# Differential attention and convolution mixer, routed experts, gated embedding output

A Trainium2 kernel in Tile, and a series of changes to it. Each change is traced through the code, then its result is given.

The kernel runs a mixer, causal attention, a merge with routing, 32 experts with two choices per token, and a final gated embedding stage over 2048 tokens. Most large matmuls split fp32 operands into a high and a low F32R part and add three products in PSUM; `split` uses ScalarE for the high part and usually VectorE for the low one. In `merge` and `moe`, weights arrive as units of [128, 1024]: `unit` loads an `eraw` tile and writes an `ewh` and an `ewl` tile, all from rotating slots. `moe` fixes each engine's order in a `manual_schedule` block, where `pull` brings in units ahead of `U` and `DN`, and `rest` handles blocks that the plan does not cover. Data dependencies and slot releases, tracked by the scheduler, order most of the rest.

## The inputs

The reference program's inputs, by name, type and shape:

~~~text
x: float32 [1, 2048, 1024]
p: float32 [1, 1, 2048, 256]
norm_mix: float32 [1, 1024]
w_in: float32 [1, 1024, 4608]
b_conv_in: float32 [1, 1024]
b_gate: float32 [1, 2048]
q_norm: float32 [1, 2, 64]
k_norm: float32 [1, 2, 64]
lambda_q1: float32 [1, 64]
lambda_k1: float32 [1, 64]
lambda_q2: float32 [1, 64]
lambda_k2: float32 [1, 64]
subln: float32 [1, 128]
w_attn_out: float32 [1, 512, 1024]
conv_w: float32 [1, 31, 512]
conv_b: float32 [1, 512]
conv_ln_g: float32 [1, 512]
conv_ln_b: float32 [1, 512]
w_conv_out: float32 [1, 512, 1024]
b_conv_out: float32 [1, 1024]
w_o: float32 [1, 1024, 1024]
norm_ffn: float32 [1, 1024]
w_router_group: float32 [1, 1024, 4]
b_router_group: float32 [1, 4]
w_router_expert: float32 [1, 1024, 32]
b_router_expert: float32 [1, 32]
w1: float32 [1, 32, 1024, 512]
w3: float32 [1, 32, 1024, 512]
w2: float32 [1, 32, 512, 1024]
norm_ple: float32 [1, 1024]
w_ple_gate: float32 [1, 1024, 1024]
b_ple_gate: float32 [1, 1024]
w_ple_proj: float32 [1, 256, 1024]
~~~

## The kernel

This version passes the check below. Parts that the changes do not touch are left out, as marked.

~~~python
import math
from contextlib import ExitStack
import numpy as np
import concourse.bass as bass
import concourse.tile as tile
from concourse import mybir
F32 = mybir.dt.float32
F32R = mybir.dt.float32r
BF16 = mybir.dt.bfloat16
I32 = mybir.dt.int32
AF = mybir.ActivationFunctionType
ALU = mybir.AluOpType
AX = mybir.AxisListType
PSUM = bass.MemoryType.PSUM
DRAM = bass.MemoryType.DRAM
P = 128
S = 2048
D = 1024
NT = S // P
NK = D // P
H = 4
HD = 64
C = 512
CW = 31
EPS = 1e-6
LAM_INIT = 0.8 - 0.6 * math.exp(0.0)
NE = 32
NG = 4
EPG = 8
FF = 512
HALF = 1024
HT = HALF // P
NBLK = S // P
GATES_LATE = 12
PR_BUFS = 11
QK_AFTER = 10
LN_AFTER = (4, 9)
LOGITS_AFTER = 2
MERGE_W = (2, 5)
AHEAD = 5
EARLY = 4
MOE_W = (8, 14)
PADS = 64
U_POOL = (2, 1)
FEW = 64
FULL, PART = P, FEW
PLAN = [[FULL, FULL], [FULL, FULL, PART]] + [[FULL, FULL]] * 3 + [[FULL, PART]] * 11 + [[FULL]] * 9 + [[PART]] * 7
SLOTS = [PLAN[s // 2 if s % 2 == 0 else NE - 1 - s // 2] for s in range(NE)]
ATTN_PSUM = (4, 1, 2, 1)
COMMON = 2
GATE_LO = "gpsimd"
AT_ENG = "scalar"
LATE_FIRST = 0
LEAD = (2, 200)
UNIT_US = 1.17
SLACK = 1.5
PV = {}
# ... lines 58 to 64 left out
NPV = _o
def f32(ap):
    return ap.bitcast(F32)
def halves(x):
    return [x[:, :1024], x[:, 1024:]]
class K:
    def __init__(self, tc, A, out, stop=None):
        self.tc, self.nc, self.A, self.out = tc, tc.nc, A, out
        self.stop = stop
    def split(self, hi, lo, x, lo_eng=None):
        nc = self.nc
        nc.scalar.activation(hi, x, AF.Copy)
        (lo_eng or nc.vector).tensor_tensor(lo, x, f32(hi), ALU.subtract)
    def mm3(self, ps, lh, ll, rh, rl, start, stop):
        nc = self.nc
        nc.tensor.matmul(ps, lh, rh, start=start, stop=False)
        nc.tensor.matmul(ps, lh, rl, start=False, stop=False)
        nc.tensor.matmul(ps, ll, rh, start=False, stop=stop)
    def pv(self, name, j=0, n=1):
        a = PV[name][0] + j
        return self.pvt[:, a : a + n]
    def build(self):
        tc, nc = self.tc, self.nc
        with ExitStack() as ctx:
            cp = ctx.enter_context(tc.tile_pool(name="const", bufs=1, reuse_waits="tile"))
            self.dr = ctx.enter_context(tc.tile_pool(name="scratch", bufs=1, space=DRAM, reuse_waits="tile"))
            self.consts(cp)
            dr = self.dr
            self.QH = dr.tile([H, P, S], F32R, name="QH")
            self.QL = dr.tile([H, P, S], F32R, name="QL")
            self.KH = dr.tile([H, P, S], F32R, name="KH")
            self.KL = dr.tile([H, P, S], F32R, name="KL")
            self.V = dr.tile([H, P, NT, 2, P], F32R, name="V")
            self.G = dr.tile([16, P, S], F32, name="G")
            self.AT = dr.tile([4, P, S], F32, name="AT")
            self.HD = dr.tile([S, D], F32, name="HD")
            self.T = dr.tile([S + PADS, D], F32, name="T")
            self.PJ = dr.tile([S // 2, D], F32, name="PJ")
            self.Y = dr.tile([2 * (S + PADS), D], F32, name="Y")
            self.ctx = ctx
            self.CT = dr.tile([4, P, S], F32, name="CT")
            with ExitStack() as uctx:
                self.up = uctx.enter_context(tc.tile_pool(name="u", bufs=1, reuse_waits="tile"))
# ... lines 108 to 113 left out
    def keep(self):
        cp = self.ctx.enter_context(self.tc.tile_pool(name="keep", bufs=1, reuse_waits="tile"))
        self.gl = cp.tile([P, NT, NG], F32, name="gl")
        self.nc.vector.memset(self.base, 0.0)
        self.dst = cp.tile([P, NBLK * NE], I32, name="dst")
        self.idx = cp.tile([P, NBLK * NE], I32, name="idx")
        self.slots = cp.tile([1, 3, NE], I32, name="slots")
        self.over = cp.tile([1, 1], I32, name="over")
        self.xp = self.ctx.enter_context(self.tc.tile_pool(name="xp", bufs=2, reuse_waits="tile"))
    def consts(self, cp):
        nc, A = self.nc, self.A
        cst = cp.tile([P, 4, P], F32, name="cst")
        self.pvt = cp.tile([P, NPV], F32, name="pvt")
        self.bc = cp.tile([P, 36 + 4 * HD], F32, name="bc")
        self.tokm = cp.tile([P, 2 * NT + 1], F32, name="tokm")
        self.maskb = cp.tile([P, P], BF16, name="maskb")
        self.identb = cp.tile([P, P], BF16, name="identb")
        self.trib = cp.tile([P, P], BF16, name="trib")
# ... lines 132 to 137 left out
        self.onesb = cp.tile([P, P], BF16, name="onesb")
        nc.vector.memset(self.onesb, 1.0)
        self.st = cp.tile([P, H, NT], F32, name="st")
        self.neglam = cp.tile([P, 1], F32, name="neglam")
        self.s0 = cp.tile([P, H, NT], F32, name="s0")
        self.ones1 = cp.tile([P, 1], F32, name="ones1")
        nc.vector.memset(self.ones1, 1.0)
        self.eps = cp.tile([P, 1], F32, name="eps")
        nc.vector.memset(self.eps, EPS)
        self.qg8 = cp.tile([P, 1], F32, name="qg8")
        nc.scalar.activation(self.neglam, self.ones1, AF.Sqrt)
        def late():
            nc.sync.dma_start(cst, A["cst"])
            nc.sync.dma_start(self.pvt, A["pv"])
            for to, i in ((self.maskb, 1), (self.identb, 0), (self.trib, 2)):
                nc.vector.tensor_copy(to, cst[:, i, :])
            nc.vector.tensor_scalar_mul(self.qg8, self.pv("qg"), 1.0 / math.sqrt(HD))
            nc.vector.memset(self.zero, 0.0)
            nc.gpsimd.dma_start(self.bc, A["bc"])
            nc.gpsimd.dma_start(self.tokm, A["tokm"])
        self.late_consts = late
    def rstd(self, pool, ss, shape, n, tag, bufs=None):
        nc = self.nc
        std = pool.tile(shape, F32, name=tag + "_std", tag=tag + "_std", bufs=bufs)
        nc.scalar.activation(std, ss, AF.Sqrt, bias=self.eps, scale=1.0 / n)
        nc.vector.reciprocal(std, std)
        return std
    def mix(self):
        tc, nc, A = self.tc, self.nc, self.A
        with ExitStack() as ctx:
            sp = ctx.enter_context(tc.tile_pool(name="sp", bufs=2, reuse_waits="tile"))
            cvp = ctx.enter_context(tc.tile_pool(name="cv", bufs=1, reuse_waits="tile"))
            wp = ctx.enter_context(tc.tile_pool(name="w", bufs=4, reuse_waits="tile"))
            px = ctx.enter_context(tc.tile_pool(name="px", bufs=4, space=PSUM, reuse_waits="tile"))
            pp = ctx.enter_context(tc.tile_pool(name="pp", bufs=4, space=PSUM, reuse_waits="tile"))
            self.sp, self.pp, self.px, self.cvp, self.gp = sp, pp, px, cvp, cvp
            self.avg512 = cvp.tile([P, P], F32, name="avg512")
            nc.vector.memset(self.avg512, 1.0 / C)
            self.halo = cvp.tile([P, 4, CW - 1], F32, name="halo")
            def gate_weights(j):
                tiles = [wp.tile([P, 4, 384], dt, name=n, tag=n, bufs=b) for n, dt, b in (("wraw", F32, 2), ("wh", F32R, 4), ("wl", F32R, 4))]
                return self.gate_weights(j, [t.rearrange("p a b -> p (a b)")[:, :1024] for t in tiles])
            def weights(src, cols, parts=(0, 1), lo_eng=None):
                hs, ls = [], []
                for q in parts:
                    raw = wp.tile([P, 4, 384], F32, name="wraw", tag="wraw", bufs=2)[:, :, :cols]
                    nc.sync.dma_start(raw, src[q])
                    wh = wp.tile([P, 4, 384], F32R, name="wh", tag="wh")[:, :, :cols]
                    wl = wp.tile([P, 4, 384], F32R, name="wl", tag="wl")[:, :, :cols]
                    self.split(wh, wl, raw, lo_eng)
                    hs += [wh[:, i, :] for i in range(4)]
                    ls += [wl[:, i, :] for i in range(4)]
                return hs, ls
            steps = [("u", 0, 0), ("u", 0, 1)]
            for hf in range(2):
# ... lines 193 to 195 left out
                if hf == 0:
                    last = [[("gate", hf, j, (n,)) for j in range(ng - 3, ng)] for n in range(2)]
                    gates = gates[:-3] + last[0] + [("u", 1, 0)] + last[1] + [("u", 1, 1)]
                    per = [3, 3, 3, len(gates) - 9]
# ... lines 200 to 215 left out
            for i, st in enumerate(steps):
                if st[0] == "u":
                    raw, also = None, ()
                    if i == 0:
                        co = cvp.tile([P, 4, HALF], F32, name="co", tag="co")
# ... lines 221 to 233 left out
                if kind == "conv" and j == 0:
                    u, nu = nu, ([[] for _ in range(NK)], [[] for _ in range(NK)])
                    if hf:
                        co = cvp.tile([P, 4, HALF], F32, name="co", tag="co")
# ... lines 238 to 256 left out
    def lam(self):
        nc, sp = self.nc, self.sp
        pr = sp.tile([P, 2, HD], F32, name="lampr", tag="sq")
        lam2 = sp.tile([P, 2], F32, name="lam2", tag="ss")
# ... lines 261 to 266 left out
    def after(self, us, f):
        self.todo.append([us, f])
    def tick(self, us):
        for x in self.todo:
            x[0] -= us
        due = [x for x in self.todo if x[0] <= 0]
        self.todo = [x for x in self.todo if x[0] > 0]
        for _, f in due:
            f()
    def flush(self):
        while self.todo:
            self.tick(1000)
    def pump(self, n):
        for f in self.taps[:n]:
            f()
        self.taps = self.taps[n:]
    def mix_u(self, t0, n, raw=None, also=()):
        nc, A, sp, px = self.nc, self.A, self.sp, self.px
        uh, ul = ([self.up.tile([P, 512], F32R, name=f"{x}{k}{n}", tag=f"{x}{k}{n}") for k in range(NK)] for x in ("uh", "ul"))
        a = t0 + n * 512
        src = A["xT"].rearrange("(k p) t -> p k t", p=P)
        ss = sp.tile([P, 4], F32, name="ss", tag="ss")
        for t in range(4):
            xt = sp.tile([P, D], F32, name="xt", tag=("qk", "vt")[t % 2])
# ... lines 291 to 295 left out
        for i in range(4):
            if also and i % 2 == 0:
                also[1 + i // 2]()
            x = raw[i] if raw else sp.tile([P, 2, 512], F32, name="xT", tag=("qk", "vt")[i % 2])
# ... lines 300 to 302 left out
        R = px.tile([P, 512], F32, name="R", tag="px")
# ... lines 304 to 309 left out
    def channel_major(self, w, u, c, n):
        ps = self.pp.tile([P, 512], F32, name="ps", tag="ps")
        cs = slice(c * P, (c + 1) * P)
        for k in range(NK):
            self.mm3(ps, w[0][k][:, cs], w[1][k][:, cs], u[0][k][n], u[1][k][n], k == 0, k == NK - 1)
        self.tick(5.2)
        return ps
    def mix_conv(self, j, t0, w, u, co):
        nc, sp = self.nc, self.sp
        cb = sp.tile([P, CW - 1 + HALF], F32, name="cb", tag="cb", bufs=3)
# ... lines 320 to 323 left out
        for n in range(2):
            pg = self.channel_major(w, u, 1, n)
            pa = self.channel_major(w, u, 0, n)
            sg = self.gp.tile([P, 512], F32, name="sg", tag="sg", bufs=4)
# ... lines 328 to 335 left out
        def tap(i):
            wi = self.pvt[:, cw + i : cw + i + 1]
            if i == 0:
                nc.vector.tensor_scalar(acc, cb[:, 0:HALF], wi, self.pv("conv_b", j), ALU.mult, ALU.add)
            else:
                nc.vector.scalar_tensor_tensor(acc, cb[:, i : i + HALF], wi, acc, ALU.mult, ALU.add)
        self.taps += [lambda i=i: tap(i) for i in range(CW)]
    def gate_weights(self, j, tiles, lo_eng=None):
        raw, wh, wl = tiles
        self.nc.sync.dma_start(raw, self.A["wg"][j])
        self.split(wh, wl, raw, lo_eng)
        return [[x[:, k * P : (k + 1) * P] for k in range(NK)] for x in (wh, wl)]
    def mix_gate(self, j, t0, w, u, ns=(0, 1)):
        nc, sp = self.nc, self.sp
        for n in ns:
            ps = self.channel_major(w, u, 0, n)
            sg = self.gp.tile([P, 512], F32, name="sg", tag="sg", bufs=4)
            nc.scalar.activation(sg, ps, AF.Identity, bias=self.pv("b_gate", j))
            nc.gpsimd.dma_start(self.G[j, :, t0 + n * 512 : t0 + (n + 1) * 512], sg)
            self.pump(3)
    def mix_head(self, h, t0, w, u):
        nc, sp, px = self.nc, self.sp, self.px
        (wh, wl), (uh, ul) = w, u
        for g in range(2):
            qk = sp.tile([P, 4, 256], F32, name="qk", tag="qk")
            ss = sp.tile([P, 4, 4], F32, name="qkss", tag="qkss")
            vt = sp.tile([P, 4, 2, P], F32R, name="vt", tag="vt")
            for i in range(4):
                ps = self.pp.tile([P, 512], F32, name="ps", tag="ps")[:, :384]
# ... lines 365 to 369 left out
                sq = sp.tile([P, 256], F32, name="sq", tag="sq")
# ... lines 371 to 378 left out
            qn = sp.tile([P, 4, 256], F32, name="qn", tag="qn", bufs=1)
# ... lines 380 to 386 left out
    def mix_qk(self, h, qn, c0):
        nc, sp, px = self.nc, self.sp, self.px
        tq = px.tile([P, 512], F32, name="tq", tag="px")
        tk = px.tile([P, 512], F32, name="tk", tag="px")
# ... lines 391 to 394 left out
        for ps, gain, DH, DL in ((tq, self.qg8, self.QH, self.QL), (tk, self.pv("kg"), self.KH, self.KL)):
            hi = sp.tile([P, 512], F32R, name="qhi", tag="qhi")
            lo = sp.tile([P, 512], F32R, name="qlo", tag="qlo")
# ... lines 398 to 401 left out
    def mix_ln(self, co, t0, n):
        nc, gp, px = self.nc, self.gp, self.px
        c = [co[:, j, n * 512 : (n + 1) * 512] for j in range(4)]
        def total(parts):
            acc = gp.tile([P, 512], F32, name="lnacc", tag="lnacc", bufs=2)
            nc.gpsimd.tensor_tensor(acc, parts(0), parts(1), ALU.add)
            for j in (2, 3):
                nc.gpsimd.tensor_tensor(acc, acc, parts(j), ALU.add)
            return acc
        def mean(x):
            ps = px.tile([P, 512], F32, name="lnps", tag="px")
            nc.tensor.matmul(ps, self.avg512, x, start=True, stop=True)
            return ps
        def centre():
            m = mean(sums)
            def square(j):
                nc.vector.tensor_tensor(c[j], c[j], m, ALU.subtract)
                sq = gp.tile([P, 512], F32, name="lnsq", tag="lnsq", bufs=2)
                nc.scalar.activation(sq, c[j], AF.Square)
                return sq
            sq = total(square)
            self.after(LN_AFTER[1], lambda: scale(sq))
        def scale(sq):
            r = self.rstd(gp, mean(sq), [P, 512], 1.0, "ln", 1)
            for j in range(4):
                nc.vector.tensor_tensor(c[j], c[j], r, ALU.mult)
                nc.scalar.activation(c[j], c[j], AF.Silu, bias=self.pv("ln_b", j), scale=self.pv("ln_g", j))
                nc.gpsimd.dma_start(self.CT[j, :, t0 + n * 512 : t0 + (n + 1) * 512], c[j])
        sums = total(lambda j: c[j])
        self.after(LN_AFTER[0] + n * 5, centre)
    def attn(self):
        tc, nc = self.tc, self.nc
        with ExitStack() as ctx:
            kp = ctx.enter_context(tc.tile_pool(name="kv", bufs=2, reuse_waits="tile"))
            sp = ctx.enter_context(tc.tile_pool(name="asp", bufs=2, reuse_waits="tile"))
            self.pS = ctx.enter_context(tc.tile_pool(name="pS", bufs=ATTN_PSUM[0], space=PSUM, reuse_waits="tile"))
            self.pO = ctx.enter_context(tc.tile_pool(name="pO", bufs=ATTN_PSUM[1], space=PSUM, reuse_waits="tile"))
            self.pT = ctx.enter_context(tc.tile_pool(name="pT", bufs=ATTN_PSUM[2], space=PSUM, reuse_waits="tile"))
            self.pp = ctx.enter_context(tc.tile_pool(name="pG", bufs=ATTN_PSUM[3], space=PSUM, reuse_waits="tile"))
            self.sp = self.asp = self.gp = sp
            late = {}
            def late_weights(j):
                if j < 16:
                    tiles = [kp.tile([P, 1024], dt, name=n, tag=n, bufs=b) for n, dt, b in (("graw", F32, 2), ("gh", F32R, 3), ("gl", F32R, 3))]
                    late[j] = self.gate_weights(j, tiles, getattr(nc, GATE_LO))
            groups = [(h, g) for h in range(H) for g in range(NT // 2)]
            def probs(h, g):
                if g == 0:
                    self.Kt = []
                    for m in range(2):
                        ms = slice(m * HD, (m + 1) * HD)
                        kt = kp.tile([P, S], F32R, name="Kt", tag="K")
# ... lines 454 to 457 left out
                Qt = kp.tile([P, 4, 256], F32R, name="Qt", tag="Q")
# ... lines 459 to 463 left out
                if g == 0:
                    self.Vt = kp.tile([P, NT, 2, P], F32R, name="Vt", tag="V", bufs=1)
# ... lines 466 to 486 left out
    def attn_probs(self, h, g, Qt, Kt):
        nc, sp = self.nc, self.asp
        nch = (2 * g + 4) // 4
        nm = sp.tile([P, 2, 2, 4], F32, name="nm", tag="nm")
        sums = sp.tile([P, 2, 2, 4], F32, name="sums", tag="sums")
        top = sp.tile([P, 2, 2], F32, name="top", tag="top")
        common = [True, nch <= COMMON]
        prs = []
        for qi in range(2):
# ... lines 496 to 498 left out
            pr = [sp.tile([P, 2, 512], F32, name="pr", tag="pr", bufs=PR_BUFS) for _ in ws]
            for m in range(2):
                scs = []
                def exps(cs, top):
                    for c in cs:
                        nc.scalar.activation(
                            pr[c][:, m, : ws[c]], scs[c][:, : ws[c]], AF.Exp, bias=top, accum_out=sums[:, qi, m, c : c + 1]
                        )
                for c, w in enumerate(ws):
                    n = max(w, 256)
                    last = c == nch - 1
                    sc = self.pS.tile([P, 512], F32, name="sc", tag="sc")
# ... lines 511 to 526 left out
        s = sp.tile([P, 2, 4], F32, name="s", tag="s")
        tot = sp.tile([P, 2, 2], F32, name="tot", tag="tot")
        rat = sp.tile([P, 2], F32, name="rat", tag="rat")
# ... lines 530 to 551 left out
    def attn_out(self, h, g, prs, Vt):
        nc, sp = self.nc, self.asp
        po = self.pO.tile([P, 512], F32, name="po", tag="po")
        out = po[:, :256]
        for b in range(g + 1):
            tp = self.pT.tile([P, 2, 256], F32, name="tp", tag="tp")
# ... lines 558 to 562 left out
            ah = sp.tile([P, 2, 256], F32R, name="ah", tag="ah")
            al = sp.tile([P, 2, 256], F32R, name="al", tag="al")
# ... lines 565 to 568 left out
        o = sp.tile([P, 256], F32, name="o", tag="o")
        nc.scalar.copy(o, out)
        getattr(nc, AT_ENG).dma_start(self.AT[h, :, g * 256 : (g + 1) * 256], o)
        sq = sp.tile([P, 256], F32, name="asq", tag="asq")
# ... lines 573 to 576 left out
    def merge(self):
        tc, nc, A = self.tc, self.nc, self.A
        with ExitStack() as ctx:
            mp = ctx.enter_context(tc.tile_pool(name="mm", bufs=1, reuse_waits="tile"))
            self.wp = ctx.enter_context(tc.tile_pool(name="mw", bufs=MERGE_W[1], reuse_waits="tile"))
            self.raws = MERGE_W[0]
            sp = ctx.enter_context(tc.tile_pool(name="msp", bufs=2, reuse_waits="tile"))
            pp = ctx.enter_context(tc.tile_pool(name="mpp", bufs=3, space=PSUM, reuse_waits="tile"))
            px = ctx.enter_context(tc.tile_pool(name="mpx", bufs=2, space=PSUM, reuse_waits="tile"))
            pr = ctx.enter_context(tc.tile_pool(name="mpr", bufs=1, space=PSUM, reuse_waits="tile"))
# ... lines 587 to 589 left out
            def fetch():
                if units:
                    ready.append(self.unit(units.pop(0)))
            def load(j, q):
                ga = sp.tile([P, 2, 512], F32, name="ga", tag="ga", bufs=3)
                nc.sync.dma_start(ga, self.G[:, :, q * 512 : (q + 1) * 512].rearrange("(m j) p s -> j p m s", m=2)[j])
                return ga
            sub8 = sp.tile([P, 1], F32, name="sub8", bufs=1)
# ... lines 598 to 602 left out
            def branch(src, q, tag):
                hi = mp.tile([P, 2048], F32R, name=tag + "h", tag=tag + "h").rearrange("p (j c) -> p j c", j=4)
                lo = mp.tile([P, 2048], F32R, name=tag + "l", tag=tag + "l").rearrange("p (j c) -> p j c", j=4)
                for j in range(4):
                    raw = sp.tile([P, 512], F32, name="braw", tag="braw", bufs=3)
                    nc.sync.dma_start(raw, src[j, :, q * 512 : (q + 1) * 512])
                    if tag == "ba":
                        R = px.tile([P, 512], F32, name="aR", tag="tps")
# ... lines 611 to 616 left out
            def constants():
                self.gffn = sp.tile([P, D], F32, name="gffn", bufs=1)
                nc.sync.dma_start(self.gffn, A["g_ffn"])
                self.wr = sp.tile([P, NK, 36], F32, name="wr", bufs=1)
# ... lines 621 to 623 left out
                self.rc = sp.tile([P, NBLK * NE + P + 2 * NE], F32, name="rc", bufs=1)
                nc.sync.dma_start(self.rc, A["rc"])
                self.tab = pr.tile([P, NBLK * NE], F32, name="tab")
# ... lines 627 to 631 left out
            merged = lambda: [mp.tile([P, NK, 512], F32R, name=n, tag=n) for n in ("mh", "ml")]
            mh, ml = merged()
            bq = [branch(self.AT, 0, "ba"), branch(self.CT, 0, "bc")]
            for q in range(4):
# ... lines 636 to 639 left out
                for j in range(NK):
# ... lines 641 to 645 left out
                    if j == 4:
                        hq = mp.tile([P, 4, D], F32, name="hq", tag="hq")
                        ss = sp.tile([P, 4, 4], F32, name="hss", tag="hss")
                        lp = pr.tile([P, 4, 36], F32, name="lp", tag="lp")
# ... lines 650 to 654 left out
                    for m in range(2):
                        ps = pp.tile([P, 512], F32, name="mps", tag="mps")
# ... lines 657 to 666 left out
                for cc in range(4):
# ... lines 668 to 670 left out
                    for t in range(4):
                        ps = pp.tile([P, 512], F32, name="mps", tag="mps")[:, :256]
# ... lines 673 to 678 left out
                        junk = sp.tile([P, 256], F32, name="junk", tag="junk")
# ... lines 680 to 691 left out
    def wait(self, x, after):
        self.tc.add_manual_dep(x.ins, after.ins.name, mybir.DependencyInfo(mybir.DependencyClass.Sync, mybir.DependencyReason.DATA))
    def step(self):
        for x in self.todo:
            x[0] -= 1
        due = [f for n, f in self.todo if n <= 0]
        self.todo = [x for x in self.todo if x[0] > 0]
        for f in due:
            f()
    def logits(self, cc, t, hq, lp):
        nc, sp = self.nc, self.sp
        ps = self.px.tile([P, 512], F32, name="tps", tag="tps")
# ... lines 704 to 706 left out
        hT = sp.tile([P, 512], F32, name="hT", tag="hT")
        nc.scalar.copy(hT, ps)
        def products():
            for i in range(4):
                k = cc * 2 + i % 2
                first, last = cc == 0 and t == 0 and i == 0, cc == 3 and t == 2 and i == 3
                nc.tensor.matmul(lp[:, t + i // 2, :], hT[:, i * P : (i + 1) * P], self.wr[:, k, :], start=first, stop=last)
        self.todo.append([1, products])
    def merge_tail(self, q, hq, ss, lp):
        nc, sp = self.nc, self.sp
        tot = sp.tile([P, 4], F32, name="htot", tag="htot")
        nc.vector.tensor_reduce(tot, ss, AX.X, ALU.add)
        r = self.rstd(sp, tot, [P, 4], D, "h")
        L = sp.tile([P, 4, NG + NE], F32, name="L", tag="L", bufs=1)
        nc.vector.tensor_tensor(L, lp, r.unsqueeze(2).to_broadcast([P, 4, 36]), ALU.mult)
        nc.vector.tensor_tensor(L, L, self.bc[:, :36].unsqueeze(1).to_broadcast([P, 4, 36]), ALU.add)
        for t in range(4):
            a = q * 512 + t * P
            tt = sp.tile([P, D], F32, name="tt", tag="tt")
# ... lines 726 to 730 left out
    def route(self, q, L):
        nc, sp = self.nc, self.sp
        V = nc.vector
        n = 0
        def new(*shape, dt=F32):
            nonlocal n
            n += 1
            return sp.tile([P, *shape], dt, name=f"r{n}", tag=f"r{n}", bufs=1)
        def bc(ap, shape, axis):
            return ap.unsqueeze(axis).to_broadcast([P, *shape])
        def first(vals, top, k):
            c, o, i = new(4, k), new(4, k), new(4)
            V.tensor_tensor(c, vals, bc(top, (4, k), 2), ALU.is_equal)
            io = bc(self.iota[:, :k], (4, k), 1)
            V.scalar_tensor_tensor(c, c, -64.0, io, ALU.mult, ALU.add)
            V.tensor_reduce(i, c, AX.X, ALU.min)
            V.tensor_tensor(o, c, bc(i, (4, k), 2), ALU.is_equal)
            return o
# ... lines 749 to 761 left out
        E = []
# ... lines 763 to 768 left out
        pre = self.pr.tile([P, 5, NE], F32, name="pre", tag="pre")
# ... lines 770 to 790 left out
        for t in range(4):
            for k in range(2):
                i = 8 * q + 2 * t + k
                oh = sp.tile([P, P], F32R, name="oh", tag="oh", bufs=3)
                V.tensor_scalar(oh, self.iota, mf[:, t, k : k + 1], None, ALU.is_equal)
                ob = sp.tile([P, NBLK * NE], F32R, name="ob", tag="ob")
                V.tensor_scalar(ob, self.rc[:, : NBLK * NE], bf[:, t, k : k + 1], self.tokm[:, i : i + 1], ALU.is_equal, ALU.mult)
                nc.tensor.matmul(self.tab, oh, ob, start=i == 0, stop=i == 2 * NT - 1)
    def pick(self):
        nc, sp = self.nc, self.sp
        V = nc.vector
        N = NBLK * NE
        diag, own32, me = self.rc[:, N : N + P], self.rc[:, N + P : N + P + NE], self.rc[:, N + P + NE : N + P + NE + 1]
        def new(name, *shape, dt=F32):
            return sp.tile([P, *shape], dt, name=name, tag="k" + name, bufs=1)
        tab = sp.tile([P, N], F32, name="tabs", tag="ob")
# ... lines 807 to 830 left out
        tp = self.px.tile([P, N], F32, name="tps", tag="tps")
        for g in range(4):
            nc.tensor.transpose(tp[:, g * P : (g + 1) * P], tab[:, g * P : (g + 1) * P], self.ident)
        turned = sp.tile([P, N], F32, name="turned", tag="hT")
        V.tensor_copy(turned, tp)
        dp = self.px.tile([P, N], F32, name="dps", tag="tps")
        for g in range(4):
            nc.tensor.matmul(dp[:, g * P : (g + 1) * P], turned[:, g * P : (g + 1) * P], bd.rearrange("p j s -> p (j s)"), start=g == 0, stop=g == 3)
        free = sp.tile([P, N], F32, name="free", tag="hT")
# ... lines 840 to 842 left out
        vp = self.pr.tile([P, 5, NE], F32, name="vp", tag="pre")
# ... lines 844 to 854 left out
    def projected(self, t, pt, w, pool, tag, o):
        for n in range(2):
            ps = pool.tile([P, 512], F32, name="pps", tag=tag)
            for k in range(2):
                a = t % 4 * 256 + k * P
                (ph, pl), (wh, wl) = pt[t % 8 // 4], w[k]
                ks, ns = slice(a, a + P), slice(n * 512, (n + 1) * 512)
                self.mm3(ps, ph[:, ks], pl[:, ks], wh[:, ns], wl[:, ns], k == 0, k == 1)
            self.nc.scalar.copy(o[:, n * 512 : (n + 1) * 512], ps)
    def project(self, parts):
        for t, tag in zip(range(0, 8, 2), ("bch", "bcl") * 2):
            o = self.mp.tile([P, 2, D], F32, name="pj", tag=tag)
            for i in range(2):
                self.projected(t + i, parts[2:], parts[:2], self.pp, "mps", o[:, i, :])
            self.nc.gpsimd.dma_start(self.PJ[t * P : (t + 2) * P, :].rearrange("(i p) d -> p i d", p=P), o)
    def moe(self):
        tc, nc, A = self.tc, self.nc, self.A
        ET = mybir.EngineType
        ctx = self.ctx
        self.wp = ctx.enter_context(tc.tile_pool(name="ew", bufs=MOE_W[1], reuse_waits="tile"))
        self.raws = MOE_W[0]
        self.ep = ctx.enter_context(tc.tile_pool(name="ep", bufs=2, reuse_waits="tile"))
        self.eu = ctx.enter_context(tc.tile_pool(name="eu", bufs=3, space=PSUM, reuse_waits="tile"))
        self.et = ctx.enter_context(tc.tile_pool(name="et", bufs=2, space=PSUM, reuse_waits="tile"))
        self.ed = ctx.enter_context(tc.tile_pool(name="ed", bufs=3, space=PSUM, reuse_waits="tile"))
        self.engines = [ET.PE, ET.Activation, ET.DVE, ET.Pool, ET.SP]
        col = lambda t, e, b: t[:, b * NE + e : b * NE + e + 1]
        W, src, last = {}, [], {}
        self.last = W
        pe, dve, pulled = 0.0, 0.0, 0
        def pull(after=None):
            nonlocal pulled, dve
            e, c = pulled // 12, pulled % 12
            if c == 0:
                W[e] = []
                if e == NE:
                    src[:] = halves(A["wpp"]) + halves(A["pT"][1]) + [A["wpg"][c, i] for c in range(2) for i in range(4)]
                elif e:
                    i = nc.values_load(self.slots[0:1, 0, e : e + 1], engines=[ET.SP], min_val=0, max_val=NE - 1)
                    src[:] = [A["we"][bass.ds(i, 1), c] for c in range(12)]
                else:
                    src[:] = [A["we"][0, c] for c in range(12)]
            W[e].append(self.unit(src[c], None, after))
            pulled += 1
            dve = max(dve, pe) + UNIT_US
        def did(us):
            nonlocal pe
            pe += us
            while dve <= pe + SLACK and pulled < 12 * NE + 12 and (pulled < MOE_W[1] or pulled - MOE_W[1] in last):
                pull()
        def small(us):
            nonlocal dve
            dve = max(dve, pe) + us
        class Job:
            def __init__(j, k, e, b, few, ends):
                j.k, j.e, j.b, j.few, j.ends = k, e, b, few, ends
                j.R = slice(0, FEW if few else P)
                j.done, j.x, j.u, j.h, j.ht, j.yd = False, None, {}, {}, {}, {}
        def rows(k):
            if k < len(jobs) and jobs[k].x is None:
                j = jobs[k]
                j.x = self.xp.tile([P, D], F32, name="xs", tag="xs")[j.R]
                self.gather(col(self.idx, j.e, j.b)[j.R], j.x)
        def X(j):
            if j is None or j.done:
                return
            j.done = True
            j.xt = self.turned(j.x, j.few)
            rows(j.k + 2)
            small(0.64 if j.few else 1.28)
            did(0.5 if j.few else 0.87)
        def U(j, f, g):
            while pulled <= 12 * j.e + 4 * f + 2 * g + 1:
                pull()
            w = W[j.e]
            if g == 0:
                j.u[f] = self.eu.tile([P, 512], F32, name="ups", tag="eu")
# ... lines 932 to 936 left out
            if j.ends:
                for c in range(2):
                    last[12 * j.e + 4 * f + 2 * g + c] = True
            if g == 1:
                j.h[f] = self.gated(j.u[f], j.few)
                small(1.1 if j.few else 0.4)
            did(1.82 if j.few else 2.72)
        def T(j, f):
            j.ht[f] = self.turn(j.h[f], j.few)
            small(0.4)
            did(0.2)
        def DN(j, f, n):
            while pulled <= 12 * j.e + 8 + 2 * f + 1:
                pull()
            if f == 0:
                j.yd[n] = self.ed.tile([P, 512], F32, name="yd", tag="ed")
            self.down(W[j.e], j.yd[n], f, j.ht[f], j.few, n)
            if f and n == 0:
                j.y = self.ep.tile([P, D], F32, name="y", tag="y")
            if f:
# ... lines 957 to 960 left out
                else:
                    nc.scalar.copy(yn, j.yd[n])
            if n and j.ends:
                for c in range(2):
                    last[12 * j.e + 8 + 2 * f + c] = True
            did(0.91 if j.few else 1.36)
            if f and n:
                self.scatter(j.y, col(self.dst, j.e, j.b), j.R)
        jobs, groups = [], []
# ... lines 970 to 980 left out
        with tc.manual_schedule(engines=set(self.engines)):
# ... lines 982 to 988 left out
            def release(n=1):
                for f in held[:n]:
                    f()
                del held[:n]
            for i, g in enumerate(groups):
# ... lines 994 to 1022 left out
                else:
                    U(a, 0, 1)
                    release()
                    if nxt[0] and not (a.few and nxt[0].few):
                        X(nxt[0])
                    U(a, 1, 0)
# ... lines 1029 to 1032 left out
                    for j in nxt:
                        X(j)
                    held = [lambda a=a: T(a, 1), lambda a=a: (DN(a, 1, 0), DN(a, 1, 1))]
            release(2)
            while pulled < 12 * NE + 12:
                pull()
            self.rest()
    def rest(self):
        tc, nc, A, engines = self.tc, self.nc, self.A, self.engines
        ET = mybir.EngineType
        some = nc.values_load(self.over[0:1, 0:1], engines=engines, min_val=0, max_val=NBLK)
        with tc.If(some > 0):
            raw = self.wp.tile([P, 1024], F32, name="eraw", tag="eraw", bufs=self.raws)
            both = self.ep.tile([P, NK, 2 * P], F32R, name="rw", tag="xt").rearrange("p a b -> p (a b)")
            hi, lo = halves(both)
            def unit(src):
                nc.sync.dma_start(raw, src)
                self.split(hi, lo, raw)
                return hi, lo
            with tc.For_i(0, NE, 1) as e:
                n = nc.values_load(self.slots[0:1, 2, bass.ds(e, 1)], engines=engines, min_val=0, max_val=NBLK)
                with tc.If(n > 0):
                    i = nc.values_load(self.slots[0:1, 0, bass.ds(e, 1)], engines=[ET.SP], min_val=0, max_val=NE - 1)
                    with tc.For_i(0, n, 1) as b:
                        x = self.ep.tile([P, D], F32, name="g", tag="y")
                        self.gather(self.column(self.idx, b * NE + e, "ix"), x)
                        xt = self.turned(x, False)
                        yd = [self.ed.tile([P, 512], F32, name="yd", tag="ed") for _ in range(2)]
                        for f in range(2):
                            u = self.eu.tile([P, 512], F32, name="ups", tag="eu")
                            for c in range(4):
                                self.products({4 * f + c: unit(A["we"][bass.ds(i, 1), 4 * f + c])}, xt, f, u, c, None)
                            ht = self.turn(self.gated(u, False), False)
                            for k in range(2):
                                wk = unit(A["we"][bass.ds(i, 1), 8 + 2 * f + k])
                                for m in range(2):
                                    ms = slice(m * 512, (m + 1) * 512)
                                    self.mm3(yd[m], ht[:, k, :], ht[:, 2 + k, :], wk[0][:, ms], wk[1][:, ms], f + k == 0, f + k == 2)
                        y = self.ep.tile([P, D], F32, name="y", tag="y")
                        for m in range(2):
                            nc.scalar.copy(y[:, m * 512 : (m + 1) * 512], yd[m])
                        self.scatter(y, self.column(self.dst, b * NE + e, "dx"), slice(0, P))
    def scatter(self, y, dst, R):
        self.nc.gpsimd.indirect_dma_start(
            out=self.Y[:, :], out_offset=bass.IndirectOffsetOnAxis(ap=dst[R], axis=0), in_=y[R], in_offset=None
        )
    def column(self, t, b, tag):
        c = self.ep.tile([P, 1], I32, name=tag, tag=tag)
        self.nc.gpsimd.tensor_copy(c, t[:, bass.ds(b, 1)])
        return c
    def unit(self, src, lo_eng=None, after=None):
        nc = self.nc
        raw = self.wp.tile([P, 1024], F32, name="eraw", tag="eraw", bufs=self.raws)
        load = nc.sync.dma_start(raw, src)
        if after:
            self.wait(load, after)
        wh = self.wp.tile([P, 1024], F32R, name="ewh", tag="ewh")
        wl = self.wp.tile([P, 1024], F32R, name="ewl", tag="ewl")
        self.split(wh, wl, raw, lo_eng)
        return wh, wl
    def gather(self, idx, xs=None):
        if xs is None:
            xs = self.xp.tile([P, D], F32, name="xs", tag="xs")
        self.gathered = self.nc.gpsimd.indirect_dma_start(
            out=xs, out_offset=None, in_=self.T[:, :], in_offset=bass.IndirectOffsetOnAxis(ap=idx, axis=0)
        )
        return xs
    def turned(self, x, few):
        nc = self.nc
        n, groups = (FEW, 1) if few else (P, 2)
        into = self.ep.tile([P, NK, 2 * n], F32R, name="xt", tag="fx" if few else "xt", bufs=1 if few else 2)
        each = NK // groups
        for g in range(groups):
            ps = self.et.tile([P, 512], F32, name="tps", tag="et")
# ... lines 1107 to 1109 left out
            s = slice(g * each, (g + 1) * each)
            self.split(into[:, s, :n], into[:, s, n:], ps.rearrange("p (k c) -> p k c", k=each))
        return into
    def both(self, ps, x, w, start, stop):
        if start:
            self.nc.tensor.matmul(ps, x, w[0], start=True, stop=False)
        self.nc.tensor.matmul(ps[:FEW], x[:, :FEW], w[1], start=False, stop=False)
        if not start:
            self.nc.tensor.matmul(ps, x, w[0], start=False, stop=stop)
    def total(self, into, ps):
        self.nc.scalar.copy(into, ps[FEW:])
        self.nc.vector.tensor_tensor(into, into, ps[:FEW], ALU.add)
    def products(self, w, xt, f, ps, g, i):
        for k in range(4 * g, 4 * g + 4) if i is not None else (2 * g, 2 * g + 1):
            wk = [x[:, k % 2 * 512 : (k % 2 + 1) * 512] for x in w[4 * f + k // 2]]
            if i != 1:
                self.nc.tensor.matmul(ps, xt[:, k, :P], wk[0], start=k == 0, stop=False)
                self.nc.tensor.matmul(ps, xt[:, k, :P], wk[1], start=False, stop=False)
            if i != 0:
                self.nc.tensor.matmul(ps, xt[:, k, P:], wk[0], start=False, stop=k == NK - 1)
    def products_few(self, w, xt, f, ps, g):
        for k in range(4 * g, 4 * g + 4):
            wk = [x[:, k % 2 * 512 : (k % 2 + 1) * 512] for x in w[4 * f + k // 2]]
            self.both(ps, xt[:, k, :], wk, k == 0, k == NK - 1)
    def gated(self, ps, few):
        nc, hd, R = self.nc, self.ep.tile([P, 256], F32, name="hd", tag="hd"), slice(0, FEW if few else P)
        if few:
            t = self.ep.tile([P, 512], F32, name="ft", tag="ft", bufs=1)[R]
            self.total(t, ps)
            ps = t
        nc.scalar.activation(hd[R], ps[:, :256], AF.Silu)
        nc.vector.tensor_tensor(hd[R], hd[R], ps[:, 256:], ALU.mult)
        return hd
    def turn(self, hd, few):
        n = FEW if few else P
        ht = self.ep.tile([P, 4, P], F32R, name="hh", tag="hh", bufs=4)
        ps = self.et.tile([P, 512], F32, name="hps", tag="et")[:, : 2 * n]
        for k in range(2):
            self.nc.tensor.transpose(ps[:, k * n : (k + 1) * n], hd[:n, k * P : (k + 1) * P], self.ident[:n, :n])
        hi, lo = (ht[:, :2, :FEW], ht[:, :2, FEW:]) if few else (ht[:, :2], ht[:, 2:])
        self.split(hi, lo, ps.rearrange("p (k c) -> p k c", k=2))
        return ht
    def down(self, w, yd, f, ht, few, n):
        for k in range(2):
            wk = [x[:, n * 512 : (n + 1) * 512] for x in w[8 + 2 * f + k]]
            start, stop = f == 0 and k == 0, f == 1 and k == 1
            if few:
                self.both(yd, ht[:, k, :], wk, start, stop)
            else:
                self.mm3(yd, ht[:, k, :], ht[:, 2 + k, :], *wk, start, stop)
    def weights(self):
        nc = self.nc
        V = nc.vector
        e = self.ep.tile([P, NT, NG + 1], F32, name="we", tag="we", bufs=1)
        den, e2 = self.ep.tile([P, NT], F32, name="den", tag="den", bufs=1), e[:, :, NG]
        m1, m2 = (self.tops[:, i, :] for i in range(1, 3))
        V.tensor_copy(e[:, :, :NG], self.gl)
        V.tensor_tensor(e2, m2, m1, ALU.subtract)
        nc.scalar.activation(e, e, AF.Exp)
        V.tensor_reduce(den, e[:, :, :NG], AX.X, ALU.add)
        V.scalar_tensor_tensor(self.wt[:, :, 1], e2, 1.0, den, ALU.add, ALU.mult)
        V.reciprocal(self.wt[:, :, 0], self.wt[:, :, 1])
        V.tensor_tensor(self.wt[:, :, 1], e2, self.wt[:, :, 0], ALU.mult)
    def ple(self):
        nc, A, ep = self.nc, self.A, self.ep
        w = self.last[NE]
        wpp, pt, wg = w[:2], w[2:4], (w[4:8], w[8:])
        big = lambda name, tag, **k: self.wp.tile([P, D], F32, name=name, tag=tag, **k)
        gb = [big(f"gb{i}", "eraw", bufs=self.raws) for i in range(2)]
        for i in range(2):
            nc.sync.dma_start(gb[i], A["gbple"][i])
        self.weights()
        order = [*range(8, NT), *range(8)]
        pj, h2, xt = {}, {}, {}
        def projection(i):
            if i >= NT:
                return
            t = order[i]
            pj[t] = big("pj", "eraw", bufs=self.raws)
            if t < 8:
                nc.sync.dma_start(pj[t], self.PJ[t * P : (t + 1) * P, :])
            else:
                self.projected(t, pt, wpp, self.ed, "ed", pj[t])
        def combined(i):
            if i >= NT:
                return
            t = order[i]
            a = t * P
            h = h2[t] = big("h2", "ewh")
            nc.sync.dma_start(h, self.HD[a : a + P, :])
            for k in range(2):
                ys = big("ys", "ewl")
                nc.sync.dma_start(ys, self.Y[:, :].rearrange("(s k) d -> s k d", k=2)[a : a + P, k, :])
                nc.vector.scalar_tensor_tensor(h, ys, self.wt[:, t, k : k + 1], h, ALU.mult, ALU.add)
            hn = ep.tile([P, D], F32, name="hn", tag="y")
            ss = ep.tile([P, 1], F32, name="pss", tag="pss")
            nc.scalar.activation(hn, h, AF.Square, accum_out=ss)
            r = self.rstd(ep, ss, [P, 1], D, "p")
            nc.vector.scalar_tensor_tensor(hn, h, r, gb[0], ALU.mult, ALU.mult)
            xt[t] = self.turned(hn, False)
        for i in range(AHEAD):
            projection(i)
        combined(0)
        for i, t in enumerate(order):
            x = xt[t]
            sg = self.xp.tile([P, D], F32, name="psg", tag="xs")
            for c in range(2):
                ps = self.eu.tile([P, 512], F32, name="gps", tag="eu")
                for k in range(NK):
                    wh, wl = (x[:, k % 2 * 512 : (k % 2 + 1) * 512] for x in wg[c][k // 2])
                    self.mm3(ps, x[:, k, :P], x[:, k, P:], wh, wl, k == 0, k == NK - 1)
                cs = slice(c * 512, (c + 1) * 512)
                nc.vector.tensor_tensor(sg[:, cs], ps, gb[1][:, cs], ALU.add)
                nc.scalar.activation(sg[:, cs], sg[:, cs], AF.Sigmoid)
                if c == 0:
                    combined(i + 1)
            projection(i + AHEAD)
            nc.vector.tensor_tensor(sg, sg, pj[t], ALU.mult)
            nc.gpsimd.tensor_tensor(sg, sg, h2[t], ALU.add)
            nc.scalar.dma_start(self.out[t * P : (t + 1) * P, :], sg)
def layout(inputs):
# ... lines 1231 to 1234 left out
    def cols(*parts):
        return np.concatenate([w[..., i : i + n] for i, n in parts], -1).transpose(0, 2, 1, 3)
    def pc(v):
        return v.reshape(-1, P).T
# ... lines 1239 to 1247 left out
    def bcast(*vs):
        v = np.concatenate(vs)
        return np.broadcast_to(v, (P, v.size))
    we, wc = a["w_attn_out"].reshape(4, P, NK, P), a["w_conv_out"].reshape(4, P, NK, P)
    w13 = np.stack([a["w1"], a["w3"]], 1).reshape(NE, 2, 4, 2, P, 2, 256)
    out = {
# ... lines 1254 to 1267 left out
        "rc": np.concatenate([
            np.broadcast_to(np.arange(NBLK * NE), (P, NBLK * NE)), np.kron(np.eye(4), np.ones((NE, NE))),
            np.tile(np.eye(NE), (4, 1)), np.broadcast_to(i[:, None] % NE, (P, NE)),
# ... lines 1271 to 1278 left out
def body(tc, A, out, stop=None):
    k = K(tc, A, out, stop)
    k.build()
    return k
def kernel(**inputs):
# ... lines 1284 to 1287 left out
    A = {k[3:]: nc.dram_tensor(k, v.shape, mybir.dt.from_np(v.dtype), kind="ExternalInput").ap() for k, v in arrays.items()}
    out = nc.dram_tensor("out", (S, D), F32, kind="ExternalOutput").ap()
# ... lines 1290 to 1294 left out
~~~

## The check

Each version is built for the chip and then run in the instruction-level simulator with its race detector on. The run must end, and the outputs must be finite and agree with the reference within bounds. A version can fail by a data race (a PSUM bank conflict among them), a semaphore race, a deadlock, NaN or inf, wrong values, a read of memory that it has not written, or a refusal by the build. The simulator fills memory that was never written with NaN and refuses most reads of bytes that still belong to an earlier tile. Tile gives a tile its slot at its first write; tiles of one tag take their slots in the order in which the code first writes them, while other ready work may be reordered; a deadlock over slots is found when the kernel is built.

## Change 1, to the kernel above

~~~diff
--- before.py
+++ after.py
@@ -52,8 +52,7 @@
 AT_ENG = "scalar"
 LATE_FIRST = 0
 LEAD = (2, 200)
-UNIT_US = 1.17
-SLACK = 1.5
+UNIT_US = 1.25
 PV = {}
 _o = 0
 for _n, _w in (
@@ -900,7 +899,7 @@
         def did(us):
             nonlocal pe
             pe += us
-            while dve <= pe + SLACK and pulled < 12 * NE + 12 and (pulled < MOE_W[1] or pulled - MOE_W[1] in last):
+            while dve <= pe and pulled < 12 * NE + 12 and (pulled < MOE_W[1] or pulled - MOE_W[1] in last):
                 pull()
         def small(us):
             nonlocal dve
~~~

The change raises `UNIT_US` to 1.25 and drops `SLACK`, which alters when `did` pulls weight units in the manual schedule. Two things are to be checked: whether the loops in `U`, `DN` and the tail still pull every unit before its first use, and whether each pull comes after the issue of the last reads of the unit whose `ewh` and `ewl` slots it takes.

`U` loops `while pulled <= 12 * j.e + 4 * f + 2 * g + 1`, and its products read entries 4f + 2g and 4f + 2g + 1. `DN` pulls through `12 * j.e + 8 + 2 * f + 1`, and `down` reads 8 + 2f and 8 + 2f + 1. The tail pulls to 12 * 32 + 12 = 396, which completes `W[NE]`. None of these bounds uses the clock, so every unit still precedes its first use. Each pull raises `dve` by at least 1.25, so the loop in `did` ends.

From unit 14 on, `did` pulls only if `pulled - MOE_W[1] in last`. `U` and `DN` set `last` for an `ends` job after issuing its reads, so an early pull takes a slot whose readers are already issued. A forced pull stands at an unmoved call. If the old clock pulled that unit earlier, its guard was met even then; if not, the point is the same.

`eraw` needs only the `split` in the same `unit` call. Every slot wait in the fixed orders therefore points backwards, and no circle forms.

Verdict: it passes the check.

Result: the version passed the check.

## Change 2, to the kernel above

~~~diff
--- before.py
+++ after.py
@@ -1042,7 +1042,7 @@
         ET = mybir.EngineType
         some = nc.values_load(self.over[0:1, 0:1], engines=engines, min_val=0, max_val=NBLK)
         with tc.If(some > 0):
-            raw = self.wp.tile([P, 1024], F32, name="eraw", tag="eraw", bufs=self.raws)
+            raw = self.ep.tile([P, D], F32, name="eraw", tag="y")
             both = self.ep.tile([P, NK, 2 * P], F32R, name="rw", tag="xt").rearrange("p a b -> p (a b)")
             hi, lo = halves(both)
             def unit(src):
~~~

The change takes the `raw` tile in `rest` from pool `ep` under tag `y` instead of from `wp` under `eraw`. Two things are to be checked: whether the two `y` slots serve `raw`, the gathered `x` and the output `y` in the order of their first writes, and whether `raw` keeps its slot through both loops, each reload waiting for the previous `split` to read it.

Pool `ep` gives tag `y` two slots. The `j.y` tiles of the expert jobs are read by `self.scatter`, issued before `rest`, so both slots come free without help from later work. Inside the inner loop the first writes come in the order gathered `x`, `raw` at the first `unit`, then `y` at `nc.scalar.copy`. `x` and `raw` take the two slots. `x` is read only in `self.turned`, and the products in `yd` depend on that result, so `x` is finished before `y` is written. `y` follows `x` in its slot, and `raw` is not asked to leave.

`raw` is created once, before both `For_i` loops. One trip calls `unit` twelve times, eight for `u` and four for `yd`. Each `nc.sync.dma_start(raw, src)` overwrites the same tile, so it is ordered behind the two reads of the previous `split`, and each `split` behind its load. The next trip's `x` lies beyond the back edge, a drain and a barrier of all engines. [P, D] is 4 KiB per partition, as other `y` tiles are, so `ep` does not grow.

Verdict: it passes the check.

Result: the version passed the check.

## Change 3, on top of change 1

~~~diff
--- before.py
+++ after.py
@@ -1184,7 +1184,7 @@
             if i >= NT:
                 return
             t = order[i]
-            pj[t] = big("pj", "eraw", bufs=self.raws)
+            pj[t] = big("pj", "ewl")
             if t < 8:
                 nc.sync.dma_start(pj[t], self.PJ[t * P : (t + 1) * P, :])
             else:
@@ -1197,7 +1197,7 @@
             h = h2[t] = big("h2", "ewh")
             nc.sync.dma_start(h, self.HD[a : a + P, :])
             for k in range(2):
-                ys = big("ys", "ewl")
+                ys = big("ys", "ewh")
                 nc.sync.dma_start(ys, self.Y[:, :].rearrange("(s k) d -> s k d", k=2)[a : a + P, k, :])
                 nc.vector.scalar_tensor_tensor(h, ys, self.wt[:, t, k : k + 1], h, ALU.mult, ALU.add)
             hn = ep.tile([P, D], F32, name="hn", tag="y")
~~~

The change moves the `pj` tiles in `ple` from tag `eraw` to `ewl`, and the `ys` tiles from `ewl` to `ewh`. Two things are to be checked: whether the `pj` tiles can pass through the `ewl` slots left by the last units without waiting on later work, and whether `h2` and `ys` can alternate in the free `ewh` slots without a circular wait.

`ewl` has 14 slots, twelve of them with the `wl` halves of `self.last[NE]`. `pj[8]` and `pj[9]` take the other two, and `pj[10]` waits for `pj[8]`, which the first pass multiplies into `sg`. That pass needs `xt[8]` and gate sums: `h2` and `ys` from `ewh`, `hn` from `y`, banks from `et` and `eu`. No further `ewl` slot is among them. Projections stalled in the three `ed` banks hold none of these, and `ple` stands outside the all-engine `manual_schedule` block, so ready work on PE and ScalarE goes ahead. Each pass frees one `pj`, and the `wl` halves of `wpp` and `pt` come free after their last projections.

`ewh` also has two slots beside twelve `wh` halves. `h2[8]` takes one; the two `ys` of t = 8 pass through the other in turn, each freed by its `scalar_tensor_tensor`. `h2[9]` then takes that slot, and its `ys` waits for `h2[8]`, last read by `nc.gpsimd.tensor_tensor(sg, sg, h2[t], ALU.add)` in the first pass. That pass needs `xt[8]` and `pj[8]`, nothing from `combined(1)`. The two slots alternate this way, and no wait is for work that needs the waiting tile.

Verdict: it passes the check.

Result: the version passed the check.

## Change 4, on top of change 3

~~~diff
--- before.py
+++ after.py
@@ -1041,7 +1041,7 @@
         ET = mybir.EngineType
         some = nc.values_load(self.over[0:1, 0:1], engines=engines, min_val=0, max_val=NBLK)
         with tc.If(some > 0):
-            raw = self.wp.tile([P, 1024], F32, name="eraw", tag="eraw", bufs=self.raws)
+            raw = self.ep.tile([P, D], F32, name="eraw", tag="y")
             both = self.ep.tile([P, NK, 2 * P], F32R, name="rw", tag="xt").rearrange("p a b -> p (a b)")
             hi, lo = halves(both)
             def unit(src):
@@ -1081,13 +1081,12 @@
         return c
     def unit(self, src, lo_eng=None, after=None):
         nc = self.nc
-        raw = self.wp.tile([P, 1024], F32, name="eraw", tag="eraw", bufs=self.raws)
-        load = nc.sync.dma_start(raw, src)
+        wl = self.wp.tile([P, 1024], F32R, name="ewl", tag="ewl", bufs=self.raws)
+        load = nc.sync.dma_start(f32(wl), src)
         if after:
             self.wait(load, after)
         wh = self.wp.tile([P, 1024], F32R, name="ewh", tag="ewh")
-        wl = self.wp.tile([P, 1024], F32R, name="ewl", tag="ewl")
-        self.split(wh, wl, raw, lo_eng)
+        self.split(wh, wl, f32(wl), lo_eng)
         return wh, wl
     def gather(self, idx, xs=None):
         if xs is None:
@@ -1141,7 +1140,7 @@
         return hd
     def turn(self, hd, few):
         n = FEW if few else P
-        ht = self.ep.tile([P, 4, P], F32R, name="hh", tag="hh", bufs=4)
+        ht = self.ep.tile([P, 4, P], F32R, name="hh", tag="hh", bufs=3)
         ps = self.et.tile([P, 512], F32, name="hps", tag="et")[:, : 2 * n]
         for k in range(2):
             self.nc.tensor.transpose(ps[:, k * n : (k + 1) * n], hd[:n, k * P : (k + 1) * P], self.ident[:n, :n])
@@ -1173,8 +1172,8 @@
         nc, A, ep = self.nc, self.A, self.ep
         w = self.last[NE]
         wpp, pt, wg = w[:2], w[2:4], (w[4:8], w[8:])
-        big = lambda name, tag, **k: self.wp.tile([P, D], F32, name=name, tag=tag, **k)
-        gb = [big(f"gb{i}", "eraw", bufs=self.raws) for i in range(2)]
+        big = lambda name, tag: self.wp.tile([P, D], F32R, name=name, tag=tag, bufs=MOE_W[tag == "ewh"]).bitcast(F32)
+        gb = [big(f"gb{i}", "ewl") for i in range(2)]
         for i in range(2):
             nc.sync.dma_start(gb[i], A["gbple"][i])
         self.weights()
~~~

The change loads each unit into its `wl` tile, splits it in place, sizes `ewl` by `self.raws`, moves the `raw` of `rest` to `y`, and cuts `hh` to three buffers. Two things are to be checked: whether the `MOE_W[1]` guard in `did` ensures a releasable `ewl` slot for every pull, and whether `ewl` holds the last twelve `wl` tiles with `gb` and `pj`.

In `moe`, `self.raws` is 8, so `ewl` of `ew` gets eight slots. `did` still asks about the unit `MOE_W[1]` = 14 back, while the slot belongs to the unit eight back; the guard no longer covers `ewl`. The twelve `wl` tiles kept for `ple` exceed eight slots even before `gb` and `pj`. Neither place holds, but both belong to `moe` and after.

`merge` comes first, since `moe` gathers by its routing. There `self.raws = MERGE_W[0]` is 2, so `ewl` of pool `mw` drops from five slots to two. `project` passes `parts[:2]` as `w` and `parts[2:]` as `pt`: four units, in the form that `fetch` makes through `self.unit`.

Two of them fill both slots, and the third's `nc.sync.dma_start(f32(wl), src)` waits. `projected` needs `w[0]` and `w[1]` with `pt[0]` for t = 0 to 3 and with `pt[1]` for 4 to 7. Neither `w` is released without both `pt`, and neither `pt` without both `w`. The third unit waits for a release, and every release waits for a unit not yet loaded. The three `hh` buffers, allocated only in `turn`, do not decide this.

Verdict: it deadlocks.

Result: the version deadlocked.

~~~text
DeadlockException: Deadlock detected!
Tile ewl_15927 (needed by I-15928, InstDMACopy from kernel.py::1085) is waiting for a slot of tag 'ewl' (without tag= or offset=, a tile's tag is its name) of pool 'mw' (bufs=2); all of that tag's slots are held by ewl_15636, ewl_15641.
Tile tps_16218 (needed by I-16219, InstMatmult from kernel.py::1107) is waiting for a slot of tag 'et' of pool 'et' (bufs=2); all of that tag's slots are held by tps_16199, tps_16206.
Tile xs_16232 (needed by I-16235, InstDMACopy from kernel.py::1094) is waiting for a slot of tag 'xs' (without tag= or offset=, a tile's tag is its name) of pool 'xp' (bufs=2); all of that tag's slots are held by xs_16033, xs_16213.
If the tiles on a line above must be live at the same time, raise bufs= for their tag or give some of them another tag.
[cut]
~~~
